# A change to a kernel

A Trainium2 kernel in raw Bass. Each change is traced through the code before it is run; then its result is given, and at the end why.

## The inputs

From the reference program:

~~~python
D_MODEL = 1024
BATCH = 1
SEQ = 2048
DEPTH = 1
CHUNK = 64
GM_BLOCK = 128
GM_HEADS = 4
GM_HEAD_DIM = 128
GM_DIM = GM_HEADS * GM_HEAD_DIM
HG_HEADS = 4
HG_DK = 128
HG_DV = 128
HG_FDIM = HG_HEADS * HG_DK
HG_IDIM = HG_HEADS * HG_DV
N_BRANCH = 2
D_FF = 2816
CONV_W = 3
EPS = 1e-6
TINY = 1e-30
LB_MAX = 0.999
IN_SIZES = (GM_DIM, GM_DIM, HG_FDIM, HG_FDIM, HG_IDIM, HG_IDIM, N_BRANCH * D_MODEL)
IN_COLS = 2 * GM_DIM + 2 * HG_FDIM + 2 * HG_IDIM + N_BRANCH * D_MODEL
kernel_name = "hybrid_gmlp_hgrn2_convffn_trunk"
_drawn_inputs = setup_inputs
def setup_inputs(seed: int = 0) -> dict:
    key = jax.random.key(seed)
    ks = jax.random.split(key, 20)
    f32 = jnp.float32
    def nrm(k, shape, scale):
        return jax.random.normal(k, shape, f32) * scale
    return {
        "x": nrm(ks[0], (BATCH, SEQ, D_MODEL), 1.0),
        "mix_norm": 1.0 + nrm(ks[1], (DEPTH, D_MODEL), 0.05),
        "w_in": nrm(ks[2], (DEPTH, D_MODEL, IN_COLS), D_MODEL ** -0.5),
        "gm_ln_g": 1.0 + nrm(ks[3], (DEPTH, GM_DIM), 0.05),
        "gm_ln_b": nrm(ks[4], (DEPTH, GM_DIM), 0.02),
        "gm_ws": nrm(ks[5], (DEPTH, GM_HEADS, GM_BLOCK, GM_BLOCK), GM_BLOCK ** -0.5),
        "gm_bs": 1.0 + nrm(ks[6], (DEPTH, GM_HEADS, GM_BLOCK), 0.1),
        "hg_lb_logits": nrm(ks[7], (DEPTH, HG_FDIM), 0.5),
        "hg_norm_g": 1.0 + nrm(ks[8], (DEPTH, HG_DV), 0.05),
        "w_br_gm": nrm(ks[9], (DEPTH, GM_DIM, D_MODEL), GM_DIM ** -0.5),
        "w_br_hg": nrm(ks[10], (DEPTH, HG_IDIM, D_MODEL), HG_IDIM ** -0.5),
        "w_out": nrm(ks[11], (DEPTH, D_MODEL, D_MODEL), D_MODEL ** -0.5),
        "ffn_norm": 1.0 + nrm(ks[12], (DEPTH, D_MODEL), 0.05),
        "w_up": nrm(ks[13], (DEPTH, D_MODEL, 2 * D_FF), D_MODEL ** -0.5),
        "conv_w": nrm(ks[14], (DEPTH, CONV_W, 2 * D_FF), CONV_W ** -0.5),
        "conv_b": nrm(ks[15], (DEPTH, 2 * D_FF), 0.02),
        "w_down": nrm(ks[16], (DEPTH, D_FF, D_MODEL), D_FF ** -0.5),
        "final_norm": 1.0 + nrm(ks[17], (D_MODEL,), 0.05),
    }
def setup_inputs(seed=0):
    import zlib
    import numpy as np
    out = dict(_drawn_inputs(seed))
    spreads = {}
    factors = {'gm_ln_g': 4.112,
     'gm_ln_b': 8.0,
     'hg_norm_g': 3.474,
     'conv_b': 4.232,
     'gm_bs': 2.955,
     'ffn_norm': 2.711}
    for name, (base, spread) in spreads.items():
        noise = np.random.default_rng([zlib.crc32(name.encode()), seed]).standard_normal(out[name].shape)
        drawn = base * np.exp(spread * noise) if base else spread * noise
        out[name] = __import__('jax').numpy.asarray(drawn.astype(out[name].dtype))
    for name, factor in factors.items():
        out[name] = (out[name] * factor).astype(out[name].dtype)
    return out
~~~

## The kernel

This version passes the check below. Parts that the changes do not touch are left out, as marked.

~~~python
import concourse.bass as bass
from concourse import mybir
F32 = mybir.dt.float32
F32R = mybir.dt.float32r
U32 = mybir.dt.uint32
ACT = mybir.ActivationFunctionType
ALU = mybir.AluOpType
P = 128
D = 1024
SEQ = 2048
TT = 512
NT = SEQ // TT
NC = TT // P
KD = D // P
NH = 4
FF = 2816
KF = FF // P
# ... lines 18 to 24 left out
U_HEAD = U_TOK + KD
# ... lines 26 to 32 left out
B_TOK = 1
B_HEAD = B_TOK + 1
# ... lines 35 to 37 left out
B_DOWN = B_UP + KF
B_TILE = B_DOWN + KD // 2 - B_TOK
# ... lines 40 to 43 left out
C_CW = C_HGN + 1
C_CB = C_CW + 3 * 2 * KF
N_PAR = C_CB + 2 * KF
class Steps:
    def __init__(self, sem, names, head_start=0):
        self.sem, self.names, self.n, self.head_start = sem, names, 0, head_start
    def did(self, name):
        assert self.names[self.n % len(self.names)] == name, (self.names[self.n % len(self.names)], name)
        self.n += 1
        return self.sem, 1
    def at(self, name, turn):
        return self.sem, turn * len(self.names) + (self.names.index(name) + 1 + self.head_start)
    def before(self, turn):
        return self.sem, turn * len(self.names) + self.head_start
def by_parity(ap):
    v = ap.rearrange("p (n a q) -> p n a q", a=2, q=P)
    return v[:, :, 0, :], v[:, :, 1, ::-1]
def parities(ap):
    v = ap.rearrange("p (a n q) -> p a n q", a=2, q=P)
    return v[:, 0, :, :], v[:, 1, :, :]
# ... lines 64 to 78 left out
def build(nc, x_t, w_units, par, masks_in, ident_in, gm_wt, ln_b, gm_bs, out):
# ... lines 80 to 90 left out
        at = top[0]
        top[0] += size
        return at
    BLK = TT * 4
# ... lines 95 to 112 left out
    lower = place("lower", [P, 4, NH])
# ... lines 114 to 118 left out
    scratch = place("scratch", [P, 8])
# ... lines 120 to 131 left out
    a_hi = place("a_hi", [P, NH, TT], F32R, arena)
    a_lo = place("a_lo", [P, NH, TT], F32R, arena + 4 * BLK)
    b_hi = place("b_hi", [P, NH, TT], F32R, arena + 8 * BLK)
    b_lo = place("b_lo", [P, NH, TT], F32R, arena + 12 * BLK)
# ... lines 136 to 139 left out
    qk, kp = place("qk", [P, TT], F32, y_at + BLK), place("kp", [P, TT], F32, y_at + 2 * BLK)
    qk_hi, qk_lo = (place(n, [P, TT], F32R, y_at + (13 + 2 * i) * BLK // 2) for i, n in enumerate(("qk_hi", "qk_lo")))
# ... lines 142 to 146 left out
    total = {}
    for s in LEVELS + [P]:
        total[s] = place(f"total{s}", [P, TT // s], F32, t_at)
# ... lines 150 to 158 left out
    og_act = place("og_act", [P, TT], F32, late)
    head_o = place("head_o", [P, TT], F32, late + BLK)
    rms_first = place("rms_first", [P, TT], F32, late + BLK)
    k_tok = place("k_tok", [P, TT], F32, late + 2 * BLK)
    scores = place("scores", [P, TT], F32, late + 3 * BLK)
# ... lines 164 to 168 left out
    sig_f, sig_nf, sig_q, sig_og = (temp(n, i) for i, n in enumerate(("sig_f", "sig_nf", "sig_q", "sig_og")))
    sq_hi, sq_lo = temp("sq_hi", 0, dt=F32R), temp("sq_lo", 2, dt=F32R)
    gm_mix, v_head = temp("gm_mix", 4), temp("v_head", 5)
    i_tok = place("i_tok", [P, NC, NH * P], F32, pool + 6 * SLOT)
    i_head = place("i_head", [P, TT])
# ... lines 174 to 188 left out
    bank = [nc.alloc_psum_tensor(f"bank{i}", [P, TT], F32) for i in range(8)]
    def sem(name):
        return nc.alloc_semaphore(name)
# ... lines 192 to 196 left out
    half_unit_in, half_hi_made = sem("half_unit_in"), sem("half_hi_made")
    back_made, sums_back = sem("back_made"), sem("sums_back")
    hx_hi_made, hx_lo_made, rms_spread = sem("hx_hi_made"), sem("hx_lo_made"), sem("rms_spread")
    raw_in = [sem("raw_in0"), sem("raw_in1")]
    hi_out = [sem("hi_out0"), sem("hi_out1")]
    lo_out = [sem("lo_out0"), sem("lo_out1")]
    both_in = [sem("both_in0"), sem("both_in1"), sem("both_in2")]
    hi_made, lo_made, unit_done = sem("hi_made"), sem("lo_made"), sem("unit_done")
# ... lines 205 to 220 stand in the diff
    out_act = Steps(sem("out_act"), ["sq0", "hi0", "sq1", "hi1"])
    out_dve = Steps(sem("out_dve"), [f"{n}{j}" for j in range(2) for n in ("f", "sum", "lo")], 1)
    ffn_pe, ffn_act = Steps(sem("ffn_pe"), ["spread"]), Steps(sem("ffn_act"), ["sum_hi", "rms"])
    ffn_dve = Steps(sem("ffn_dve"), ["sum_lo", "inv"])
    res_act = Steps(sem("res_act"), ["sq"])
    res_dve = Steps(sem("res_dve"), ["sum"], 1)
    zero_dve = Steps(sem("zero_dve"), ["scores", "sum_out", "sum_down", "sum_n"])
    first_ssq, first_diag, last_ssq, last_diag = sem("first_ssq"), sem("first_diag"), sem("last_ssq"), sem("last_diag")
    next_act, next_dve = Steps(sem("next_act"), ["sum_hi"]), Steps(sem("next_dve"), ["sum_lo"])
    norm_pe = Steps(sem("norm_pe"), ["spread"])
    norm_act = Steps(sem("norm_act"), ["rms"] + [f"hi{c}" for c in range(KD)])
    pre_act = Steps(sem("pre_act"), ["sq"])
    pre_dve = Steps(sem("pre_dve"), ["sum"], 1)
    names = ["inv", "f0"]
    for c in range(KD):
        names += ([f"f{c + 1}"] if c + 1 < KD else []) + [f"lo{c}"]
    norm_dve = Steps(sem("norm_dve"), names)
    up_tap, up_act = Steps(sem("up_tap"), ["c0", "c1"]), Steps(sem("up_act"), ["silu", "g_hi"])
    up_z = Steps(sem("up_z"), ["in0", "keep0", "in1", "keep1"])
    up_dve = Steps(sem("up_dve"), ["d0", "e0", "d1", "e1", "g", "g_lo"])
    half_done, last_add, last_sq = sem("half_done"), sem("last_add"), sem("last_sq")
    last_rms, last_inv, last_spread, last_out = sem("last_rms"), sem("last_inv"), sem("last_spread"), sem("last_out")
    HT = TT // 2
    tokens_of = [slice(n * HT, (n + 1) * HT) for n in range(2)]
    done_act, done_dve = Steps(sem("done_act"), ["sum_hi"]), Steps(sem("done_dve"), ["sum_lo"])
    fin_pe, fin_act = Steps(sem("fin_pe"), ["spread"]), Steps(sem("fin_act"), ["rms"])
    fin_dve = Steps(sem("fin_dve"), ["inv"] + [f"o{c}" for c in range(KD)], 1)
# ... lines 248 to 250 left out
    def par_dyn(c, i):
        return params[:, bass.ds(c + i, 1)]
    mask_of, at = {0: masks[:, 0:TT]}, TT
# ... lines 254 to 276 left out
    def _(sp):
        def load_raw(u):
            src = w_units[(u + KD // 2) % KD if u < U_HEAD else u]
            if u == 0:
                sp.dma_start(raw[0][:, 0:NC, :], src[:, 0:NC, :]).then_inc(half_unit_in, 16)
                sp.dma_start(raw[0][:, NC:KD, :], src[:, NC:KD, :]).then_inc(raw_in[0], 16)
# ... lines 283 to 380 left out
    def _(act):
# ... lines 382 to 396 left out
        def norm_rms(turn):
            if turn == 0:
                act.wait_ge(first_ssq, 1)
                act.activation(tok_n[:, 0, :], bank[5][:, 0:NC + 2], ACT.Sqrt, bias=eps[:, 0:1],
                               scale=1.0 / D).then_inc(*norm_act.did("rms"))
                return
            act.wait_ge(*norm_pe.at("spread", turn))
            act.activation(rms_next[:, :], bank[7][:, :], ACT.Sqrt, bias=eps[:, 0:1],
                           scale=1.0 / D).then_inc(*norm_act.did("rms"))
# ... lines 406 to 410 left out
        act.activation(lower[:, 1, :], lower[:, 0, :], ACT.Exp).then_inc(pro_act, 1)
        for j in range(2):
            act.sem_inc(evac[j], 1)
        def first_hi(c):
            act.wait_ge(x_first_in[c], 16)
            act.activation(hx_hi[:, c, :], x_in[:, c, :], ACT.Copy, scale=par_col(C_MIXN + c)).then_inc(hx_hi_made, 1)
        def first_weights(j):
            act.wait_ge(raw_in[j], 16)
            act.activation(w_hi[j], raw[j][:, :, :], ACT.Copy).then_inc(hi_made, 1)
        first_hi(0)
        act.wait_ge(half_unit_in, 16)
        act.activation(w_hi[0][:, 0:NC, :], raw[0][:, 0:NC, :], ACT.Copy).then_inc(half_hi_made, 1)
        act.wait_ge(raw_in[0], 16)
        act.activation(w_hi[0][:, NC:KD, :], raw[0][:, NC:KD, :], ACT.Copy).then_inc(hi_made, 1)
# ... lines 425 to 434 left out
        def final_rms(turn):
            act.wait_ge(*fin_pe.at("spread", turn))
            act.activation(rms_done[:, :], bank[5][:, :], ACT.Sqrt, bias=eps[:, 0:1],
                           scale=1.0 / D).then_inc(*fin_act.did("rms"))
        for t in range(0, NT):
            if t:
                act.wait_ge(*res_dve.before(t * KD))
                act.activation(r_hi[:, :], sum_r[:, :], ACT.Copy).then_inc(*done_act.did("sum_hi"))
            for u in range(4):
# ... lines 444 to 446 left out
                if t == 0:
# ... lines 448 to 457 left out
                    if u == 3:
                        act.wait_ge(*norm_pe.at("spread", 0))
                        act.activation(rms_first[:, :], bank[7][:, :], ACT.Copy).then_inc(rms_spread, 1)
                        act.wait_ge(*norm_dve.at("inv", 0))
            def by_rms(c):
                return tok_n[:, 1, c:c + 1] if t == 0 else 1.0
            for c in range(NC):
                freed = (evac[V_BANKS[c]], 1) if c >= 2 else tok_act.did(f"v{c}")
                act.activation(v_tok[:, c, :], bank[V_BANKS[c]][:, :], ACT.Gelu, scale=by_rms(c)).then_inc(*freed)
            for u in range(4, 8):
                if t == 0:
                    norm_hi(0, 2 * (u - 4), 2 * (u - 4) + 2)
                unit_behind(t, U_TOK + u)
            for c in range(NC):
                act.activation(i_tok[:, c, :], bank[4 + c][:, :], ACT.Copy,
                               scale=by_rms((0, 2, NC, NC + 1)[c])).then_inc(*tok_act.did(f"i{c}"))
# ... lines 474 to 479 stand in the diff
                act.wait_ge(*tok_act.at(f"i{NC - 1}", t))
                act.activation(blocks(i_head[:, :], P), i_tok[:, :, bass.ts(h, P)],
                               ACT.Copy).then_inc(*head_act.did("i_head"))
# ... lines 483 to 488 stand in the diff
                act.activation(qk_hi[:, :], qk[:, :], ACT.Copy).then_inc(*head_act.did("qk_hi"))
                unit_behind(t, U_HEAD + 2, u)
                if h == 0 and t:
                    act.wait_ge(out_sent, t * 16 * KD)
                act.activation(gate_a_head[:, h, :], bank[0][:, :], ACT.Sigmoid).then_inc(evac[0], 1)
                unit_behind(t, U_HEAD + 3, u)
                act.activation(sig_og[:, :], bank[1][:, :], ACT.Sigmoid).then_inc(*head_act.did("sig_og"))
# ... lines 496 to 502 stand in the diff
                act.activation(head_o[:, :], bank[4][:, :], ACT.Square).then_inc(*head_act.did("o_sq"))
                act.wait_ge(*head_act.at("o_sq", it))
                act.activation(sq_hi[:, :], head_o[:, :], ACT.Copy).then_inc(*head_act.did("sq_hi"))
# ... lines 506 to 511 stand in the diff
                unit_behind(t, U_MIX + 4 * p + 1)
                act.activation(gate_b[NH + p], bank[1][:, :], ACT.Sigmoid).then_inc(evac[1], 1)
                for j in range(2):
                    unit_behind(t, U_MIX + 4 * p + 2 + j)
            for p in range(0, KD // 2):
                it = t * (KD // 2) + p
                for j in range(2):
                    unit_behind(t, U_OUT + j, p * 2)
                    act.wait_ge(evac[j], t * B_TILE + p + (B_OUT + 1))
# ... lines 521 to 527 left out
                    act.activation(h_hi[:, p * 2 + j, :], h_f32[j][:, :], ACT.Copy).then_inc(*out_act.did(f"hi{j}"))
            act.wait_ge(*out_dve.before((t + 1) * (KD // 2)))
            act.activation(r_hi[:, :], sum_r[:, :], ACT.Copy).then_inc(*ffn_act.did("sum_hi"))
            unit_behind(t, U_UP)
            act.wait_ge(*ffn_pe.at("spread", t))
            act.activation(rms_inv[:, :], bank[5][:, :], ACT.Sqrt, bias=eps[:, 0:1],
                           scale=1.0 / D).then_inc(*ffn_act.did("rms"))
            def last_tap(f, j):
                act.wait_ge(evac[j], t * B_TILE + f + (B_UP + 1))
                if j == 0 and f:
                    act.wait_ge(*up_act.at("silu", t * KF + f - 1))
                act.activation(conv[j][:, :], z[j][:, 2:TT + 2], ACT.Identity, bias=par_col(C_CB + f + j * KF),
                               scale=par_col(C_CW + 4 * KF + f + j * KF)).then_inc(*up_tap.did(f"c{j}"))
# ... lines 541 to 543 left out
            def g_upper(f):
                act.wait_ge(*up_dve.at("g", t * KF + f))
                act.activation(g_hi[:, f, :], g_f32[:, :], ACT.Copy).then_inc(*up_act.did("g_hi"))
# ... lines 547 to 557 left out
            for p in range(KD // 2):
                for j in range(2):
                    if (t, p, j) == (NT - 1, KD // 2 - 1, 1):
                        continue
                    for part in range(3):
                        unit_behind(t, U_DOWN + 6 * p + 3 * j + part)
                        if t + 1 == NT:
                            continue
# ... lines 566 to 568 left out
                        if p == 1 and j == 1 and part == 2:
                            act.wait_ge(*pre_dve.before((t + 1) * KD + KD))
                            act.activation(n_hi[:, :], sum_n[:, :], ACT.Copy).then_inc(*next_act.did("sum_hi"))
# ... lines 572 to 580 left out
        for n in range(2):
# ... lines 582 to 584 left out
            act.activation(tok_r[:, 0, 2 * n:2 * n + 2], bank[4 + n][:, 0:2], ACT.Sqrt, bias=eps[:, 0:1],
                           scale=1.0 / D).then_inc(last_rms, 1)
    @block.vector
    def _(dve):
# ... lines 589 to 641 left out
        def first_lo(c):
            dve.wait_ge(hx_hi_made, c + 1)
            dve.scalar_tensor_tensor(out=hx_lo[:, c, :], in0=x_in[:, c, :], scalar=par_col(C_MIXN + c),
                                     in1=hx_hi[:, c, :].bitcast(F32), op0=ALU.mult,
                                     op1=ALU.subtract).then_inc(hx_lo_made, 1)
        def backwards(hi, lo):
            for dst, src in ((back_hi, hi), (back_lo, lo)):
                v = src[:, :, :].bitcast(F32).rearrange("p k (n a q) -> p k n a q", a=2, q=P)
                dve.tensor_copy(dst[:, :, :, :], v[:, :, :, 1, ::-1]).then_inc(back_made, 1)
# ... lines 651 to 656 left out
        dve.tensor_copy(blocks(sum_r[:, 0:TT // 2], P), by_parity(sum_n[:, :])[1]).then_inc(sums_back, 1)
# ... lines 658 to 663 left out
        def final_out(turn):
            dve.wait_ge(*done_act.at("sum_hi", turn))
            dve.tensor_tensor(r_lo[:, :], sum_r[:, :], r_hi[:, :].bitcast(F32), ALU.subtract).then_inc(*done_dve.did("sum_lo"))
# ... lines 667 to 669 left out
            dve.reciprocal(rms_done[:, :], rms_done[:, :]).then_inc(*fin_dve.did("inv"))
            dve.wait_ge(*fin_dve.at("inv", turn))
            for c in range(KD):
                dve.scalar_tensor_tensor(out=res[:, c, :], in0=res[:, c, :], scalar=par_col(C_FINN + c),
                                         in1=rms_done[:, :], op0=ALU.mult,
                                         op1=ALU.mult).then_inc(*fin_dve.did(f"o{c}"))
        for t in range(0, NT):
            dve.memset(scores[:, :], 0.0).then_inc(*zero_dve.did("scores"))
            if t:
                final_out(t - 1)
            for c in range(NC):
                if c < 2:
                    dve.wait_ge(*tok_act.at(f"v{c}", t))
                else:
                    dve.wait_ge(evac[V_BANKS[c]], t * B_TILE + B_HEAD)
                dve.bn_stats(out=stats[:, c, :], in_=v_tok[:, c, :]).then_inc(*ln_dve.did(f"bn{c}"))
            if t == 0:
                dve.wait_ge(consts_in, N_CONST)
                dve.wait_ge(pro_pe, 1)
                dve.tensor_tensor(gm_b[:, :, :], blocks(bank[3][:, :], P), blocks(bs_row[:, :], P),
                                  ALU.add).then_inc(pro_dve, 1)
# ... lines 691 to 693 left out
            dve.memset(scratch[:, 0:1], 0.0)
            for c in range(NC):
                dve.bn_aggr(out=moments[:, c, :], in_=stats[:, c, :]).then_inc(*ln_dve.did(f"ag{c}"))
            dve.wait_ge(*ln_act.at("std", t))
            dve.reciprocal(spreads[:, 1, :], spreads[:, 0, :]).then_inc(*ln_dve.did("inv"))
            def weights_lo(u):
                if t:
                    return
                dve.wait_ge(lo_made, u)
                dve.wait_ge(hi_made, u + 1)
# ... lines 704 to 709 stand in the diff
                next_lo = U_HEAD + 6 * h + 2
# ... lines 711 to 725 stand in the diff
                for n, (sig, q) in enumerate(zip(by_parity(sig_q[:, :]), by_parity(bank[1][:, :]))):
                    op = dve.tensor_tensor(parities(q0[:, :])[n], sig, q, ALU.mult)
                op.then_inc(evac[1], 1)
                then("floor")
                dve.wait_ge(evac[1], used + 1)
                dve.tensor_tensor(qk[:, :], q0[:, :], kp[:, :], ALU.mult).then_inc(*head_dve.did("qk"))
                dve.tensor_tensor(qp[:, :], q0[:, :], total[1][:, :], ALU.mult).then_inc(*head_dve.did("qp1"))
                then("qp1")
                def queries(s):
                    return q_right[s][:, :].rearrange("p (a n s) -> p a n s", a=2, s=s)
                dve.tensor_copy(queries(1), half_of(qp[:, :], 1, True)).then_inc(*head_dve.did("qr1"))
                weights_lo(next_lo + 1)
                for s in LEVELS:
                    if s > 1:
                        then(f"t{s}")
                    if s == 16:
                        weights_lo(next_lo + 2)
                    t_l, t_r = (half_of(total[s][:, :], 1, n)[:, :, :, 0] for n in (False, True))
                    if s == 16:
                        dve.wait_ge(*head_act.at("qk_hi", it))
                        dve.tensor_tensor(qk_lo[:, :], qk[:, :], qk_hi[:, :].bitcast(F32),
                                          ALU.subtract).then_inc(*head_dve.did("qk_lo"))
                    k_l = interleaved(k_first[s][:, :], s)
                    dve.tensor_copy(k_l, half_of(kp[:, :], s, False)).then_inc(*head_dve.did(f"kc{s}"))
                    then(f"kc{s}")
                    dve.tensor_tensor(half_of(kp[:, :], s, False), k_l, spread(t_r, s),
                                      ALU.mult).then_inc(*head_dve.did(f"kl{2 * s}"))
                    dve.tensor_tensor(total[2 * s][:, :].rearrange("p (a n) -> p a n", a=2), t_l, t_r,
                                      ALU.mult).then_inc(*head_dve.did(f"t{2 * s}"))
                for s in LEVELS:
                    q_r = half_of(qp[:, :], s, True)
                    t_l = half_of(total[s][:, :], 1, False)[:, :, :, 0]
                    if s > 1:
                        then(f"qp{s}")
                        dve.tensor_copy(queries(s), q_r).then_inc(*head_dve.did(f"qr{s}"))
                    if s == 16:
                        dve.wait_ge(*head_act.at("sig_og", it))
                        dve.tensor_tensor(og_act[:, :], sig_og[:, :], bank[1][:, :], ALU.mult).then_inc(evac[1], 1)
                        weights_lo(next_lo + 3)
                    then(f"qr{s}")
                    dve.tensor_tensor(q_r, queries(s), spread(t_l, s), ALU.mult).then_inc(*head_dve.did(f"qp{2 * s}"))
                dve.wait_ge(*ln_dve.at("inv", t))
                for c in range(NC):
                    dve.tensor_scalar(v_head[:, c * P:(c + 1) * P], v_tok[:, c, bass.ts(h, P)], moments[:, c, 0:1],
                                      spreads[:, 1, c:c + 1], ALU.subtract, ALU.mult).then_inc(*head_dve.did(f"vh{c}"))
                for n, (s, made, before) in enumerate(((1, "s1", f"vh{NC - 1}"), (0, "s1", "m1"), (2, "s2_4", "m0"),
                                                       (4, "s2_4", "m2"), (8, "s8_16", "m4"), (16, "s8_16", "m8"),
                                                       (32, "s32_64", "m16"), (64, "s32_64", "m32"))):
                    dve.wait_ge(*zero_dve.at("scores", t))
                    dve.wait_ge(*head_pe.at(made, it))
                    then(before)
                    dve.memset(scratch[:, n:n + 1], 0.0)
                    if s:
                        dve.copy_predicated(half_of(scores[:, :], s, True),
                                            mask_of[s].rearrange("p (a n s) -> p a n s", a=2, s=s),
                                            level_out(s).rearrange("p (a n s) -> p a n s", a=2, s=s)).then_inc(*head_dve.did(f"m{s}"))
                    else:
                        dve.copy_predicated(scores[:, :], mask_of[0], bank[4][:, :]).then_inc(*head_dve.did("m0"))
                dve.tensor_copy(state[:, 0, :], carry[:, h, :]).then_inc(*head_dve.did("st0"))
                weights_lo(next_lo + 4)
# ... lines 786 to 791 stand in the diff
                                             op1=ALU.add).then_inc(*head_dve.did(f"st{c + 1}"))
                dve.wait_ge(*head_pe.at("mix", it))
                dve.scalar_tensor_tensor(out=blocks(gm_mix[:, :], P), in0=blocks(bank[3][:, :], P),
                                         scalar=par_dyn(C_LNG, h),
                                         in1=gm_b[:, bass.ds(h, 1), :].broadcast_to([P, NC, P]),
                                         op0=ALU.mult, op1=ALU.add).then_inc(*head_dve.did("mix"))
                dve.wait_ge(*head_act.at("sq_hi", it))
                dve.tensor_tensor(sq_lo[:, :], head_o[:, :], sq_hi[:, :].bitcast(F32),
                                  ALU.subtract).then_inc(*head_dve.did("sq_lo"))
                then("mix")
# ... lines 802 to 814 stand in the diff
                for n, o in enumerate(parities(head_o[:, :])):
                    og = og_act[:, :].rearrange("p (n a q) -> p n a q", a=2, q=P)[:, :, n, :]
# ... lines 817 to 827 stand in the diff
                def then(name):
                    dve.wait_ge(*mix_dve.at(name, t * (KD // 2) + p))
                if c >= NH:
                    dve.wait_ge(evac[1], t * B_TILE + (B_MIX + c - NH + 1))
                dve.wait_ge(unit_done, t * UNITS + (U_MIX + 4 * p + 2 + j + 1))
                dve.tensor_tensor(br_b[:, :], gate_b[c], bank[4 + j][:, :],
                                  ALU.mult).then_inc(*mix_dve.did(f"b{j}"))
                dve.tensor_tensor(br_a[:, :], gate_a[c], bank[6 + j][:, :],
                                  ALU.mult).then_inc(*mix_dve.did(f"a{j}"))
                then(f"a{j}")
                dve.tensor_tensor(y_f32[:, :], br_a[:, :], br_b[:, :], ALU.add).then_inc(*mix_dve.did(f"y{j}"))
                then(f"y{j}")
                dve.tensor_copy(y_hi[:, c, :], y_f32[:, :]).then_inc(*mix_dve.did(f"y_hi{j}"))
                then(f"y_hi{j}")
                dve.tensor_tensor(y_lo[:, c, :], y_f32[:, :], y_hi[:, c, :].bitcast(F32),
                                  ALU.subtract).then_inc(*mix_dve.did(f"y_lo{j}"))
            dve.memset(sum_r[:, :], 0.0).then_inc(*zero_dve.did("sum_out"))
            for p in range(0, KD // 2):
# ... lines 846 to 848 left out
                for j in range(2):
                    c = p * 2 + j
                    dve.wait_ge(unit_done, t * UNITS + p * 2 + (U_OUT + j + 1))
                    dve.tensor_tensor(res[:, c, :], res[:, c, :], bank[j][:, :], ALU.add).then_inc(evac[j], 1)
                    dve.wait_ge(evac[j], t * B_TILE + p + (B_OUT + 1))
                    dve.wait_ge(*out_dve.before(it))
                    dve.tensor_scalar(h_f32[j][:, :], res[:, c, :], par_dyn(C_FFNN + j, p * 2), None,
                                      ALU.mult).then_inc(*out_dve.did(f"f{j}"))
# ... lines 857 to 859 left out
                    dve.tensor_tensor(sum_r[:, :], sum_r[:, :], sq_r[:, :], ALU.add).then_inc(*out_dve.did(f"sum{j}"))
                    dve.wait_ge(*out_act.at(f"hi{j}", it))
                    dve.tensor_tensor(h_lo[:, c, :], h_f32[j][:, :], h_hi[:, c, :].bitcast(F32),
                                      ALU.subtract).then_inc(*out_dve.did(f"lo{j}"))
            dve.wait_ge(*out_dve.before((t + 1) * (KD // 2)))
            dve.wait_ge(*ffn_act.at("sum_hi", t))
            dve.tensor_tensor(r_lo[:, :], sum_r[:, :], r_hi[:, :].bitcast(F32), ALU.subtract).then_inc(*ffn_dve.did("sum_lo"))
            dve.wait_ge(*ffn_act.at("rms", t))
            dve.reciprocal(rms_inv[:, :], rms_inv[:, :]).then_inc(*ffn_dve.did("inv"))
            def column(f, j):
                it, col = t * KF + f, t * (2 * KF) + f + j * KF
                dve.wait_ge(unit_done, t * UNITS + f * 2 + (U_UP + j + 1))
                dve.wait_ge(*ffn_dve.at("inv", t))
                if it:
                    dve.wait_ge(*up_dve.at(f"e{j}", it - 1))
                dve.tensor_tensor(z[j][:, 2:TT + 2], bank[2 * (f % 2) + j][:, :], rms_inv[:, :], ALU.mult).then_inc(evac[j], 1)
                dve.tensor_scalar(z[j][:, 0:2], halo[:, col, :], 1.0, None, ALU.mult).then_inc(*up_z.did(f"in{j}"))
                dve.wait_ge(evac[j], t * B_TILE + f + (B_UP + 1))
                dve.tensor_scalar(halo[:, col + 2 * KF, :], z[j][:, TT:TT + 2], 1.0, None,
                                  ALU.mult).then_inc(*up_z.did(f"keep{j}"))
            def taps(f, j):
# ... lines 881 to 883 left out
                for tap, name in ((1, "d"), (0, "e")):
                    if tap == 0:
                        dve.wait_ge(*up_dve.at(f"d{j}", it))
                    dve.scalar_tensor_tensor(out=conv[j][:, :], in0=z[j][:, tap:TT + tap],
                                             scalar=par_col(C_CW + 2 * KF * tap + f + j * KF), in1=conv[j][:, :],
                                             op0=ALU.mult, op1=ALU.add).then_inc(*up_dve.did(f"{name}{j}"))
# ... lines 890 to 963 left out
    def _(pe):
        def products(t, u, i, dst, rhs_hi, rhs_lo, n, first=True, last=True, off=0, ready=None, done=True,
# ... lines 966 to 968 left out
            if ready is None:
                weights_here(pe, t, u, False)
                for k in range(n):
                    pe.matmul(dst, w_hi[slot][:, off + k, :], rhs_hi(k), start=first and k == 0, stop=False)
                    pe.matmul(dst, w_hi[slot][:, off + k, :], rhs_lo(k), start=False, stop=False)
# ... lines 974 to 977 left out
                for k in range(n):
                    mm = pe.matmul(dst, w_lo[slot][:, off + k, :], rhs_hi(k), start=False, stop=last and k == n - 1)
            else:
                weights_here(pe, t, u, True)
                for k in range(n):
                    pe.wait_ge(*ready[0](k))
                    pe.matmul(dst, w_hi[slot][:, off + k, :], rhs_hi(k), start=first and k == 0, stop=False)
                    pe.matmul(dst, w_lo[slot][:, off + k, :], rhs_hi(k), start=False, stop=False)
                    pe.wait_ge(*ready[1](k))
                    mm = pe.matmul(dst, w_hi[slot][:, off + k, :], rhs_lo(k), start=False, stop=last and k == n - 1)
            if done:
                mm.then_inc(unit_done, 1)
        def from_h(t, u, i, b, uses, ready=None, to=None, within=None, of=None):
            pe.wait_ge(evac[b], uses)
            products(t, u, i, bank[b if to is None else to][:, :], lambda k: h_hi[:, k, :], lambda k: h_lo[:, k, :], KD, ready=ready,
                     within=within, of=of)
        def token_sums(dst, sums):
            for c in range(NC):
                mm = pe.matmul(dst[:, c:c + 1], sums[:, c * P:(c + 1) * P], ones[:, 0:1], start=True, stop=True)
            return mm
        def norm_spread(dst, diag, made, pe_steps):
            pe.wait_ge(made, 1)
            pe.matmul(dst[:, :], ones[:, :], diag[:, :], start=True, stop=True).then_inc(*pe_steps.did("spread"))
        def sums_spread(dst, hi, lo, made, pe_steps):
            pe.wait_ge(*made)
            pe.matmul(dst[:, :], ones_r[:, :], hi[:, :], start=True, stop=False)
            pe.matmul(dst[:, :], ones_r[:, :], lo[:, :], start=False, stop=True).then_inc(*pe_steps.did("spread"))
# ... lines 1005 to 1008 left out
        def for_tokens(t, n, dst, is_v):
# ... lines 1010 to 1014 left out
            for k in range(2 * n, 2 * n + 2):
                cols = slice((k % 2) * NC, (k % 2 + 1) * NC)
                w = [w_hi[slot][:, cols, :], w_lo[slot][:, cols, :]]
                if is_v:
                    pe.wait_ge(*norm_act.at(f"hi{k}", t))
                    pe.wait_ge(*norm_dve.at(f"lo{k}", t))
                for c in range(NC):
                    hi, lo = (columns(*of, k, c, is_v) for of in ((h_hi, back_hi), (h_lo, back_lo)))
                    if is_v and k == 0 and c >= 2:
                        pe.wait_ge(evac[V_BANKS[c]], t * B_TILE + B_TOK)
                    pe.matmul(dst[c][:, :], hi, w[0], start=k == 0, stop=False)
# ... lines 1026 to 1033 stand in the diff
            for pair in range(NC // 2):
                dst, q_r = (ap.rearrange("p (a n) -> p a n", a=2)[:, :, pair * P // 2:(pair + 1) * P // 2]
                            for ap in (level_out(s), q_right[s][:, :]))
                mm = pe.matmul(dst, k_first[s][:, pair * P:(pair + 1) * P], q_r, start=True, stop=True)
            return mm
        def for_first_tokens(n, dst, is_v):
            slot, n4 = slot_of(0, U_TOK + n), n % 4
            if n:
                weights_here(pe, 0, U_TOK + n, False)
# ... lines 1043 to 1046 left out
            for lower in range(2):
                if lower:
                    weights_here(pe, 0, U_TOK + n, True)
                for k in range(2 * n4, 2 * n4 + 2):
                    cols = slice((k % 2) * NC, (k % 2 + 1) * NC)
                    if n == 0 and k == 1:
                        weights_here(pe, 0, U_TOK, False)
                    if is_v and not lower:
                        pe.wait_ge(hx_hi_made, k + 1)
                        pe.wait_ge(hx_lo_made, k + 1)
                    for c in range(NC):
                        hi, lo = (columns(*of, k, c, is_v) for of in ((hx_hi, back_hi), (hx_lo, back_lo)))
                        if lower:
                            mm = pe.matmul(dst[c][:, :], hi, w_lo[slot][:, cols, :], start=False, stop=k == KD - 1)
                            continue
                        if is_v and k == 0 and c >= 2:
                            pe.wait_ge(evac[V_BANKS[c]], B_TOK)
                        if n == 4 and k == 0 and c == NC - 1:
                            pe.wait_ge(rms_spread, 1)
                        pe.matmul(dst[c][:, :], hi, w_hi[slot][:, cols, :], start=k == 0, stop=False)
                        pe.matmul(dst[c][:, :], lo, w_hi[slot][:, cols, :], start=False, stop=False)
            mm.then_inc(unit_done, 1)
# ... lines 1069 to 1071 left out
        for t in range(0, NT):
            for n in range(4):
                if t == 0:
                    for_first_tokens(n, [bank[b] for b in V_BANKS], True)
                    if n == 2:
# ... lines 1077 to 1079 left out
                        for c in range(NC // 2):
                            mm = pe.matmul(bank[5][:, NC + c:NC + c + 1], sum_r[:, c * P:(c + 1) * P], ones[:, 0:1],
                                           start=True, stop=True)
                        mm.then_inc(first_ssq, 1)
                    if n == 3:
                        norm_spread(bank[7], diag_n, first_diag, norm_pe)
                    continue
# ... lines 1087 to 1096 left out
            if t == 0:
                pe.wait_ge(pro_pool, 3)
                for h in range(NH):
                    mm = pe.matmul(bank[3][:, h * P:(h + 1) * P], lnb_row[:, h * P:(h + 1) * P], gm_w[:, h, :],
                                   start=True, stop=True)
                mm.then_inc(pro_pe, 1)
                pe.wait_ge(*norm_act.at(f"hi{KD - 1}", 0))
                pe.wait_ge(*norm_dve.at(f"lo{KD - 1}", 0))
            def o_sum(h):
                pe.wait_ge(*head_act.at("sq_hi", t * NH + h))
                pe.matmul(bank[5][:, :], ones_r[:, :], sq_hi[:, :], start=True, stop=False)
                pe.wait_ge(*head_dve.at("sq_lo", t * NH + h))
                pe.matmul(bank[5][:, :], ones_r[:, :], sq_lo[:, :], start=False, stop=True).then_inc(*head_pe.did("o_sum"))
            for h in range(0, NH):
                it = t * NH + h
                u = h * 6
                used = t * B_TILE + h * 3 + B_HEAD
                from_h(t, U_HEAD, u, 0, used, within=o_sum if h else None, of=h - 1)
                from_h(t, U_HEAD + 1, u, 1, used)
                from_h(t, U_HEAD + 2, u, 0, used + 1)
# ... lines 1117 to 1122 stand in the diff
                pe.matmul(bank[4][:, :], ones_r[:, :], qk_hi[:, :], start=True, stop=False)
                pe.wait_ge(*head_dve.at("qk_lo", it))
# ... lines 1125 to 1131 stand in the diff
                    pe.wait_ge(*head_dve.at(f"qr{b}", it))
                    level(b).then_inc(*head_pe.did(f"s{a}_{b}"))
                from_h(t, U_HEAD + 5, u, 1, used + 2)
# ... lines 1135 to 1147 stand in the diff
                for c in range(NC):
                    cols = slice(c * P, (c + 1) * P)
                    mm = pe.matmul(bank[3][:, cols], v_head[:, cols], gm_w[:, h, :], start=True, stop=True)
                mm.then_inc(*head_pe.did("mix"))
            def gates(u, uses):
                for j in range(2):
                    from_h(t, U_MIX + j, u, j, uses, within=o_sum if u == 0 and j == 0 else None, of=NH - 1)
            def branches(j, u):
                products(t, U_MIX + 2 + j, u, bank[4 + j][:, :], lambda k: b_hi[:, k, :],
                         lambda k: b_lo[:, k, :], NH, done=False)
# ... lines 1158 to 1164 stand in the diff
                gates(p * 4, t * B_TILE + p + B_MIX)
                for j in range(2):
                    pe.wait_ge(*mix_dve.at(f"a{j}", t * (KD // 2) + p - 1))
                    branches(j, p * 4)
            def project(i, uses, ready=None):
                for j in range(2):
                    pe.wait_ge(evac[j], uses)
                    products(t, U_OUT + j, i, bank[j][:, :], lambda k: y_hi[:, k, :], lambda k: y_lo[:, k, :], KD,
                             ready=ready if j == 0 else None)
            project(0, t * B_TILE + B_OUT, (lambda k: mix_dve.at(f"y_hi{k % 2}", t * (KD // 2) + k // 2),
                                            lambda k: mix_dve.at(f"y_lo{k % 2}", t * (KD // 2) + k // 2)))
            for p in range(1, KD // 2):
                project(p * 2, t * B_TILE + p + B_OUT)
            def pair(k):
                return t * (KD // 2) + k // 2
            from_h(t, U_UP, 0, 0, t * B_TILE + B_UP, (lambda k: out_act.at(f"hi{k % 2}", pair(k)),
                                                      lambda k: out_dve.at(f"lo{k % 2}", pair(k))))
            sums_spread(bank[5], r_hi, r_lo, ffn_dve.at("sum_lo", t), ffn_pe)
            pe.wait_ge(evac[1], t * B_TILE + B_UP)
# ... lines 1184 to 1187 left out
            for f in range(1, KF):
                for j in range(2):
                    from_h(t, U_UP + j, f * 2, j, t * B_TILE + (f - 1) + B_UP, to=2 * (f % 2) + j)
# ... lines 1191 to 1199 left out
            for c in range(KD - (t == NT - 1)):
                pe.wait_ge(evac[c % 2], t * B_TILE + (B_DOWN + c // 2 - (c < 2)))
                down(c, 0, up_dve.at("g_lo", t * KF + (KF - 1)) if c == 0 else None)
                if c == 4 and t + 1 < NT:
                    sums_spread(bank[7], n_hi, n_lo, next_dve.at("sum_lo", t), norm_pe)
        def last_sums(n):
            pe.wait_ge(*res_dve.before(NT * KD - 1))
            pe.wait_ge(last_sq, n + 1)
            for c in range(2):
                at = slice((2 * n + c) * P, (2 * n + c + 1) * P)
                pe.matmul(bank[4 + n][:, c:c + 1], sum_r[:, at], ones[:, 0:1], start=True, stop=False)
                mm = pe.matmul(bank[4 + n][:, c:c + 1], sq_r[:, at], ones[:, 0:1], start=False, stop=True)
            mm.then_inc(last_ssq, 1)
# ... lines 1213 to 1215 left out
        pe.wait_ge(evac[1], (NT - 1) * B_TILE + (B_DOWN + KD // 2 - 1))
        for n in range(2):
            for part in range(3):
                u, a, b = U_DOWN + 3 * (KD - 1) + part, DOWN_SPLIT[part], DOWN_SPLIT[part + 1]
                slot = slot_of(NT - 1, u)
                weights_here(pe, NT - 1, u, True)
# ... lines 1222 to 1224 left out
                for k in range(b - a):
                    mm = pe.matmul(bank[1 + n][:, 0:HT], w_lo[slot][:, k, :], g_hi[:, a + k, tokens_of[n]], start=False,
# ... lines 1227 to 1240 left out
def _units(inputs):
    import numpy as np
    def unit(w, col, k0=0, k1=None):
# ... lines 1244 to 1250 left out
    for at in (i_at, v_at):
# ... lines 1252 to 1286 left out
def kernel(**inputs):
# ... lines 1288 to 1294 left out
    for at, a in ((C_MIXN, inputs["mix_norm"][0]), (C_FFNN, inputs["ffn_norm"][0]), (C_FINN, inputs["final_norm"]),
                  (C_LB, inputs["hg_lb_logits"][0]), (C_LNG, inputs["gm_ln_g"][0]), (C_HGN, inputs["hg_norm_g"][0]),
                  (C_CW, inputs["conv_w"][0]), (C_CB, inputs["conv_b"][0])):
        cols = _columns(a)
# ... lines 1299 to 1317 left out
~~~

## The check

Each version is built for the chip and then run in the instruction-level simulator with its race detector on. The run must end, and the outputs must be finite and agree with the reference within bounds. A version can fail by a data race, a semaphore race, a deadlock, NaN or inf, wrong values, a read of memory that it has not written, or a refusal by the build. The simulator fills memory that was never written with NaN and refuses most reads of bytes that still belong to an earlier tile.

## Change 1, to the kernel above

~~~diff
--- before.py
+++ after.py
@@ -205,16 +205,17 @@
     evac = [sem("evac0"), sem("evac1")]
     N_CONST = 16 * 3
     tok_act = Steps(sem("tok_act"), ["v0", "v1"] + [f"i{c}" for c in range(NC)])
-    head_act = Steps(sem("head_act"), ["i_head", "sig_f", "sig_q", "qk_hi", "sig_og", "k_tok", "o_sq", "sq_hi", "o_rms"])
+    head_act = Steps(sem("head_act"), ["i_head", "sig_f", "forget", "k", "sig_q", "qk_hi", "sig_og", "k_tok", "o_sq", "sq_hi", "o_rms", "a_hi"])
     head_pe = Steps(sem("head_pe"), ["s1", "k_tok", "s2_4", "s8_16", "s32_64", "update", "o", "mix", "o_sum"])
-    names = ["forget", "floor", "qk", "qp1", "qr1"]
+    names = ["floor", "qk", "qp1", "qr1"]
     for s in LEVELS:
         names += (["qk_lo"] if s == 16 else []) + [f"kc{s}", f"kl{2 * s}", f"t{2 * s}"]
     for s in LEVELS:
         names += ([f"qr{s}"] if s > 1 else []) + [f"qp{2 * s}"]
-    head_dve = Steps(sem("head_dve"), ["k"] + names + [f"vh{c}" for c in range(NC)]
+    head_dve = Steps(sem("head_dve"), names + [f"vh{c}" for c in range(NC)]
                      + ["m1", "m0", "m2", "m4", "m8", "m16", "m32", "m64", "st0", "st1", "st2", "st3", "st4",
-                        "mix", "sq_lo", "a", "a_hi", "a_lo", "inv", "unit", "b", "b_hi", "b_lo"])
+                        "mix", "sq_lo", "a", "inv", "a_lo", "unit", "b"])
+    b_act, b_dve = Steps(sem("b_act"), ["b_hi"]), Steps(sem("b_dve"), ["b_lo"])
     ln_dve = Steps(sem("ln_dve"), [f"bn{c}" for c in range(NC)] + [f"ag{c}" for c in range(NC)] + ["inv"])
     ln_act = Steps(sem("ln_act"), ["std"])
     mix_dve = Steps(sem("mix_dve"), [f"{n}{j}" for j in range(2) for n in ("b", "a", "y", "y_hi", "y_lo")], 1)
@@ -474,6 +475,9 @@
             act.wait_ge(*ln_dve.at(f"ag{NC - 1}", t))
             act.activation(spreads[:, 0, :], moments[:, :, 1], ACT.Sqrt, bias=eps[:, 0:1]).then_inc(*ln_act.did("std"))
             act.wait_ge(pro_dve, 8)
+            def b_upper(h):
+                act.wait_ge(*head_dve.at("b", t * NH + h))
+                act.activation(b_hi[:, h, :], og_act[:, :], ACT.Copy).then_inc(*b_act.did("b_hi"))
             for h in range(0, NH):
                 it = t * NH + h
                 u = h * 6
@@ -483,6 +487,17 @@
                 unit_behind(t, U_HEAD, u)
                 act.activation(sig_f[:, :], bank[0][:, :], ACT.Sigmoid).then_inc(*head_act.did("sig_f"))
                 act.activation(sig_nf[:, :], bank[0][:, :], ACT.Sigmoid, scale=-1.0).then_inc(evac[0], 1)
+                keep = lower[:, 3, bass.ds(h, 1)]
+                act.wait_ge(*head_act.at("sig_f", it))
+                for dst, src in zip(parities(total[1][:, :]), by_parity(sig_f[:, :])):
+                    op = act.activation(dst, src, ACT.Identity, bias=lower[:, 2, bass.ds(h, 1)], scale=keep)
+                op.then_inc(*head_act.did("forget"))
+                act.wait_ge(evac[0], t * B_TILE + h * 3 + B_HEAD + 1)
+                for dst, src in zip(parities(kp[:, :]), by_parity(sig_nf[:, :])):
+                    op = act.activation(dst, src, ACT.Copy, scale=keep)
+                op.then_inc(*head_act.did("k"))
+                if h:
+                    b_upper(h - 1)
                 unit_behind(t, U_HEAD + 1, u)
                 act.activation(sig_q[:, :], bank[1][:, :], ACT.Sigmoid).then_inc(*head_act.did("sig_q"))
                 act.wait_ge(*head_dve.at("qk", it))
@@ -496,7 +511,8 @@
                 unit_behind(t, U_HEAD + 4, u)
                 act.activation(gate_b_head[:, h, :], bank[0][:, :], ACT.Sigmoid).then_inc(evac[0], 1)
                 act.wait_ge(*head_pe.at("k_tok", it))
-                act.activation(k_tok[:, :], bank[2][:, :], ACT.Copy).then_inc(*head_act.did("k_tok"))
+                tokens = (NC - (t == NT - 1)) * P
+                act.activation(k_tok[:, 0:tokens], bank[2][:, 0:tokens], ACT.Copy).then_inc(*head_act.did("k_tok"))
                 unit_behind(t, U_HEAD + 5, u)
                 act.activation(u_act[:, h, :], bank[1][:, :], ACT.Gelu).then_inc(evac[1], 1)
                 act.wait_ge(*head_pe.at("o", it))
@@ -506,6 +522,9 @@
                 act.wait_ge(*head_pe.at("o_sum", it))
                 act.activation(head_o[:, :], bank[5][:, :], ACT.Sqrt, bias=eps[:, 0:1],
                                scale=1.0 / P).then_inc(*head_act.did("o_rms"))
+                act.wait_ge(*head_dve.at("a", it))
+                act.activation(a_hi[:, h, :], gm_mix[:, :], ACT.Copy).then_inc(*head_act.did("a_hi"))
+            b_upper(NH - 1)
             for p in range(KD // 2):
                 unit_behind(t, U_MIX + 4 * p)
                 act.activation(gate_a[NH + p], bank[0][:, :], ACT.Sigmoid).then_inc(evac[0], 1)
@@ -704,6 +723,10 @@
                 dve.wait_ge(lo_out[u % 2], 16 * (u // 2))
                 dve.tensor_tensor(w_lo[u % 2], raw[u % 2][:, :, :], w_hi[u % 2].bitcast(F32),
                                   ALU.subtract).then_inc(lo_made, 1)
+            def b_lower(h):
+                dve.wait_ge(*b_act.at("b_hi", t * NH + h))
+                dve.tensor_tensor(b_lo[:, h, :], og_act[:, :], b_hi[:, h, :].bitcast(F32),
+                                  ALU.subtract).then_inc(*b_dve.did("b_lo"))
             for h in range(0, NH):
                 it = t * NH + h
                 used = t * B_TILE + h * 3 + B_HEAD
@@ -711,15 +734,7 @@
                 keep = lower[:, 3, bass.ds(h, 1)]
                 def then(name):
                     dve.wait_ge(*head_dve.at(name, it))
-                dve.wait_ge(evac[0], used + 1)
-                for dst, src in zip(parities(kp[:, :]), by_parity(sig_nf[:, :])):
-                    op = dve.tensor_scalar(dst, src, keep, None, ALU.mult)
-                op.then_inc(*head_dve.did("k"))
-                dve.wait_ge(*head_act.at("sig_f", it))
-                for dst, src in zip(parities(total[1][:, :]), by_parity(sig_f[:, :])):
-                    op = dve.tensor_scalar(dst, src, keep, lower[:, 2, bass.ds(h, 1)], ALU.mult, ALU.add)
-                op.then_inc(*head_dve.did("forget"))
-                then("forget")
+                dve.wait_ge(*head_act.at("forget", it))
                 dve.tensor_scalar(total[1][:, :], total[1][:, :], TINY, None, ALU.max).then_inc(*head_dve.did("floor"))
                 weights_lo(next_lo)
                 dve.wait_ge(*head_act.at("sig_q", it))
@@ -786,6 +801,9 @@
                 dve.wait_ge(*head_pe.at("update", it))
                 for c in range(NC):
                     then(f"st{c}")
+                    if (t, c) == (NT - 1, NC - 1):
+                        dve.memset(scratch[:, 0:1], 0.0).then_inc(*head_dve.did(f"st{c + 1}"))
+                        continue
                     dve.scalar_tensor_tensor(out=state[:, c + 1, :] if c + 1 < NC else carry[:, h, :],
                                              in0=state[:, c, :], scalar=total[P][:, lain(c):lain(c) + 1],
                                              in1=bank[2][:, lain(c) * P:(lain(c) + 1) * P], op0=ALU.mult,
@@ -802,13 +820,12 @@
                 dve.wait_ge(evac[1], used + 3)
                 dve.tensor_tensor(gm_mix[:, :], gm_mix[:, :], u_act[:, h, :], ALU.mult).then_inc(*head_dve.did("a"))
                 then("a")
-                dve.tensor_scalar(a_hi[:, h, :], gm_mix[:, :], 1.0, None, ALU.mult).then_inc(*head_dve.did("a_hi"))
-                then("a_hi")
-                dve.tensor_tensor(a_lo[:, h, :], gm_mix[:, :], a_hi[:, h, :].bitcast(F32),
-                                  ALU.subtract).then_inc(*head_dve.did("a_lo"))
                 weights_lo(next_lo + 5)
                 dve.wait_ge(*head_act.at("o_rms", it))
                 dve.reciprocal(head_o[:, :], head_o[:, :]).then_inc(*head_dve.did("inv"))
+                dve.wait_ge(*head_act.at("a_hi", it))
+                dve.tensor_tensor(a_lo[:, h, :], gm_mix[:, :], a_hi[:, h, :].bitcast(F32),
+                                  ALU.subtract).then_inc(*head_dve.did("a_lo"))
                 then("inv")
                 dve.tensor_tensor(head_o[:, :], head_o[:, :], bank[4][:, :], ALU.mult).then_inc(*head_dve.did("unit"))
                 then("unit")
@@ -817,11 +834,7 @@
                     op = dve.scalar_tensor_tensor(out=og, in0=o[:, :, ::-1] if n else o, scalar=par_col(C_HGN), in1=og,
                                                   op0=ALU.mult, op1=ALU.mult)
                 op.then_inc(*head_dve.did("b"))
-                then("b")
-                dve.tensor_scalar(b_hi[:, h, :], og_act[:, :], 1.0, None, ALU.mult).then_inc(*head_dve.did("b_hi"))
-                then("b_hi")
-                dve.tensor_tensor(b_lo[:, h, :], og_act[:, :], b_hi[:, h, :].bitcast(F32),
-                                  ALU.subtract).then_inc(*head_dve.did("b_lo"))
+            b_lower(NH - 1)
             dve.wait_ge(evac[0], t * B_TILE + B_MIX)
             for c in range(KD):
                 p, j = c // 2, c % 2
@@ -1026,8 +1039,8 @@
                     pe.matmul(dst[c][:, :], hi, w[1], start=False, stop=False)
                     mm = pe.matmul(dst[c][:, :], lo, w[0], start=False, stop=k == KD - 1)
             mm.then_inc(unit_done, 1)
-        def flip(dst, src):
-            for c in range(NC):
+        def flip(dst, src, chunks):
+            for c in range(chunks):
                 mm = pe.transpose(dst[:, c * P:(c + 1) * P], src[:, c * P:(c + 1) * P], ident[:, :])
             return mm
         def level(s):
@@ -1117,6 +1130,7 @@
                 from_h(t, U_HEAD + 3, u, 1, used + 1)
                 pe.wait_ge(*tok_act.at(f"i{NC - 1}", t))
                 pe.wait_ge(*head_dve.at("qr1", it))
+                pe.wait_ge(*head_act.at("k", it))
                 pe.wait_ge(*head_dve.at("kc1", it))
                 level(1)
                 pe.wait_ge(*head_act.at("qk_hi", it))
@@ -1125,7 +1139,7 @@
                 pe.matmul(bank[4][:, :], ones_r[:, :], qk_lo[:, :], start=False, stop=True).then_inc(*head_pe.did("s1"))
                 from_h(t, U_HEAD + 4, u, 0, used + 2)
                 pe.wait_ge(*head_dve.at(f"kl{P}", it))
-                flip(bank[2], kp).then_inc(*head_pe.did("k_tok"))
+                flip(bank[2], kp, NC - (t == NT - 1)).then_inc(*head_pe.did("k_tok"))
                 for a, b in ((2, 4), (8, 16), (32, 64)):
                     pe.wait_ge(*head_dve.at(f"qr{a}", it))
                     level(a)
@@ -1135,13 +1149,16 @@
                 pe.wait_ge(*head_dve.at("m64", it))
                 pe.wait_ge(*head_act.at("k_tok", it))
                 pe.wait_ge(*head_act.at("i_head", it))
-                for c in range(NC):
+                for c in range(NC - (t == NT - 1)):
                     cols = slice(c * P, (c + 1) * P)
                     mm = pe.matmul(bank[2][:, cols], k_tok[:, cols], i_head[:, cols], start=True, stop=True)
                 mm.then_inc(*head_pe.did("update"))
                 for c in range(NC):
                     cols = slice(lain(c) * P, (lain(c) + 1) * P)
-                    pe.matmul(bank[4][:, cols], i_head[:, cols], scores[:, cols], start=True, stop=False)
+                    none_yet = t == 0 and c == 0
+                    mm = pe.matmul(bank[4][:, cols], i_head[:, cols], scores[:, cols], start=True, stop=none_yet)
+                    if none_yet:
+                        continue
                     pe.wait_ge(*head_dve.at(f"st{c}", it))
                     mm = pe.matmul(bank[4][:, cols], state[:, c, :], qp[:, cols], start=False, stop=True)
                 mm.then_inc(*head_pe.did("o"))
@@ -1158,7 +1175,7 @@
                 products(t, U_MIX + 2 + j, u, bank[6 + j][:, :], lambda k: a_hi[:, k, :],
                          lambda k: a_lo[:, k, :], NH, off=NH)
             gates(0, t * B_TILE + B_MIX)
-            pe.wait_ge(*head_dve.at("b_lo", t * NH + (NH - 1)))
+            pe.wait_ge(*b_dve.at("b_lo", t * NH + (NH - 1)))
             for j in range(2):
                 branches(j, 0)
             for p in range(1, KD // 2):
~~~

### Trace

1. Hunks in order.
   - Semaphore tables: `forget`, `k` and `a_hi` move to `head_act`; `k`, `forget`, `a_hi`, `b_hi`, `b_lo` leave `head_dve`; `inv` precedes `a_lo`; new `b_act` and `b_dve` have one name each.
   - Scalar engine: `b_upper` is defined (`og_act` to `b_hi`); `total[1]` and `kp` are written in the head loop; `b_upper(h - 1)` is called if `h`; the `k_tok` copy is shortened on the last tile; `a_hi` is written from `gm_mix`; `b_upper(NH - 1)` follows the loop.
   - Vector engine: `b_lower` is defined (`og_act`, `b_hi` to `b_lo`); the `kp`/`total[1]` writes are removed; the last state step becomes a memset of `scratch`; the `a_hi` write is removed and `a_lo` moved; the `b_hi`/`b_lo` block is replaced by `b_lower(NH - 1)` after the loop.
   - Tensor engine: `flip` takes a chunk count; a wait for `k` is added; update matmuls are shortened on the last tile; the state matmul is skipped for `t == 0, c == 0`; the wait before `branches` moves to `b_dve`.

2. Do the `did` calls follow the new tables? The scalar engine issues i_head, sig_f, forget, k, sig_q, qk_hi, sig_og, k_tok, o_sq, sq_hi, o_rms, a_hi: twelve names in table order. The vector engine's printed tail issues mix, sq_lo, a, inv, a_lo, unit, b, which also matches. `b_act` and `b_dve` have a single name, so their assertion holds however many times they are called. That means the builder's assertion cannot detect a missing call on either of them.

3. Is the new `forget`/`k` production ordered? `act.wait_ge(*head_act.at("sig_f", it))` covers the same-engine read of `sig_f`. `sig_nf` increments `evac[0]`, and the wait is `t * B_TILE + h * 3 + B_HEAD + 1`, the value that the removed vector code called `used + 1`. The operands are SBUF fp32 tensors with `[P, 1]` scale and bias from `lower`, inputs that the Trainium skill's ScalarE page describes for an ACTIVATE. `parities` and `by_parity` are used as before.

4. Do readers of `kp` and `total[1]` wait for the new writer? The floor waits for `forget`. `qk` reads `kp` after the wait for `sig_q`, a later count of the same `head_act` semaphore than `k`. Tensor `level(1)` has `pe.wait_ge(*head_act.at("k", it))`. Could the scalar engine overwrite `kp` for head h+1 while head h still uses it? Its last steps in head h wait for `o_sum` and for `a`. The vector engine issues `a` after the levels and state steps, and head h's `k_tok` flip had to finish before the scalar `k_tok` copy. That closes.

5. Does the shortened last tile read anything missing? At t = 3 the flip and copy cover columns 0 to 383, and the update loop covers c = 0, 1, 2. State steps c = 0..2 read `lain(c)` columns of bank 2. By `parities` (even blocks first), the four chunks lie as 0, 2, 1, 3, if the left-out `lain` is that map, so chunk 3 is the unused one. `st4` at t = 3 is replaced by a memset that still increments. The tensor engine waits only up to `st3`.

6. Is the skipped matmul at t = 0, c = 0 sound? `stop=none_yet` closes that column group with the scores product alone. The dropped term is `state[:, 0, :]`, copied from `carry`; its initial value stands in left-out lines, and a zero carry before the first tile makes the term vanish. For c = 1 to 3 `mm` is reassigned, so the `o` increment rides on the last matmul.

7. `a_hi` and `a_lo`: the scalar engine waits for `a`, writes `a_hi`, and increments. The vector engine waits `head_act.at("a_hi", it)` before `a_lo`. For a cycle: `a_hi` sits behind `o_rms` on the scalar engine, which needs `sq_lo`, issued by the vector engine before `a`. The vector `inv` needs only `o_rms`. No cycle appears. The next head's `mix` write of `gm_mix` comes after the `a_lo` that waited for `a_hi`.

8. `b_upper`: calls happen at h = 1, 2, 3 with arguments 0, 1, 2, then once with 3. That gives four `b_act` increments per tile. At t = 0 `b_act` reaches 4. Each waits for `head_dve.at("b", ...)`, which the vector engine increments once per head. Is `og_act` overwritten too early? For head h+1 the vector engine writes `og_act` after `head_act.at("sig_og", it)`, and the scalar engine issues `sig_og` after `b_upper(h)`; its queue is strict FIFO by the Trainium skill's PSUM page. That closes for `b_upper`.

9. `b_lower`: how many calls happen per tile? The definition stands before `for h in range(0, NH):`. Inside that loop, the changed hunks add the wait for `forget`, the `st` memset, and the moved `a_lo`; none calls `b_lower`. The name is new, so an unchanged left-out line cannot call it. The hunk offsets agree as well: +19 before the definition, +23 after it, +15 after the removed `k`/`forget` block, +18, +17, then +13. No added line is hidden between hunks. The only call is `b_lower(NH - 1)` after the loop. So `b_lo[:, 0..2, :]` is never written.

10. Count at t = 0: `b_lower(3)` waits for `b_act` at `0 * 4 + 3`, value 4, which is reached. It then makes the first `did("b_lo")`, so `b_dve` = 1. The tensor engine runs `gates(0, ...)` and then `pe.wait_ge(*b_dve.at("b_lo", t * NH + (NH - 1)))`. With one name and no head start, `at` gives `3 * 1 + (0 + 1 + 0)` = 4. The semaphore holds 1 and needs 4.

11. Can `b_dve` grow further? The next increment is the vector engine's `b_lower(NH - 1)` at t = 1. Before that, in tile 0's mixing loop, c = 0, it executes `dve.wait_ge(unit_done, t * UNITS + (U_MIX + 4 * p + 2 + j + 1))`, which needs the `branches(0, 0)` product. That product is behind the tensor engine's wait. The scalar engine also stops, at `unit_behind(t, U_MIX + 4 * p + 2 + j)` or soon after. Nothing else increments `b_dve`, so the wait is permanent.

12. Does an earlier failure outrank it? The unwritten `b_lo` heads are read only by `branches`, which never starts, so no NaN or unwritten read comes first. Steps 3 to 8 left no unordered access in the printed lines of tile 0. The aliasing offsets of `kp`, `total[1]` and `og_act` are partly left out, which leaves a small residue.

13. Forecast: tile 0 should stop on the tensor engine at the `b_dve` wait for 4 while the count stands at 1, on every schedule. The vector engine in turn waits on `unit_done`. The result is a deadlock, ahead of any wrong value from the missing `b_lo` for heads 0 to 2.

Verdict before the run: it deadlocks (chance of passing: 3 in 100).

### Result

The version deadlocked.

~~~text
DeadlockException: Deadlock detected!
simulate(): machine quiescent with 17 timeline(s) still parked — deadlock:
  core 0 I-12548: parked on SemWait { wait: SyncWait { sync_type: semaphore, id: 143, ant_name: Some("b_dve"), wait_mode: sem_ge_imm, wait_value: Some(4), wait_reg: None }, receive_overhead_ns: 12 }
  core 0 I-2007: parked on SemWait { wait: SyncWait { sync_type: semaphore, id: 133, ant_name: Some("hi_made"), wait_mode: sem_ge_imm, wait_value: Some(37), wait_reg: None }, receive_overhead_ns: 8 }
  core 0 I-2469: parked on SemWait { wait: SyncWait { sync_type: semaphore, id: 135, ant_name: Some("unit_done"), wait_mode: sem_ge_imm, wait_value: Some(35), wait_reg: None }, receive_overhead_ns: 4 }
  core 0 I-386: parked on SemWait { wait: SyncWait { sync_type: semaphore, id: 133, ant_name: Some("hi_made"), wait_mode: sem_ge_imm, wait_value: Some(37), wait_reg: None }, receive_overhead_ns: 0 }
  core 0 I-5608: parked on SemWait { wait: SyncWait { sync_type: semaphore, id: 135, ant_name: Some("unit_done"), wait_mode: sem_ge_imm, wait_value: Some(35), wait_reg: None }, receive_overhead_ns: 7 }
[cut]
~~~

## Trying a fix

Steps 9 to 11 found it: the tensor engine parks on `b_dve` for 4 while tile 0 gives 1, and other engines park on `unit_done` 35 and `hi_made` 37. The repair supplies `b_lower(h - 1)` in the vector head loop, before `og_act` is rewritten; lowering the count would leave `b_lo` unwritten.

~~~diff
--- before.py
+++ after.py
@@ -738,4 +738,6 @@
                 dve.tensor_scalar(total[1][:, :], total[1][:, :], TINY, None, ALU.max).then_inc(*head_dve.did("floor"))
                 weights_lo(next_lo)
+                if h:
+                    b_lower(h - 1)
                 dve.wait_ge(*head_act.at("sig_q", it))
                 for n, (sig, q) in enumerate(zip(by_parity(sig_q[:, :]), by_parity(bank[1][:, :]))):
~~~

Three calls in the loop and one after it give four `b_dve` steps per tile. Each new wait needs only `b_upper(h - 1)`, which the scalar engine reaches after `k` and before `sig_q`, so no cycle forms, and `og_act` is still intact. The remaining risk is a hidden race: `kp` and `total[1]` changed writer and share addresses with buffers in left-out lines. Chance of passing: 85 in 100.

The patched version passed the check.

The run confirms that four `b_lower` calls per tile meet the awaited count and that no hidden fault stops the simulator; the patched version was not run on a chip. The patch cures the fault and gives up no part of the change. The call could also stand later in the head loop, before the `og_act` write at `s == 16`. That `kp` and `total[1]` share addresses with other buffers was a guess at left-out lines.

## Why change 1 failed

The code decides this case: a wait passes only when its semaphore reaches the awaited count. Before the change, `b_lo` was a name of `head_dve`, made by the vector engine inside each head. Its assertion demanded the step in every head, and the count awaited for the last head included the earlier ones. With one name in `b_dve`, neither the table nor the assertion asks for the missing calls.

A chip would hang as well (not run): the Trainium skill's debugging page names unsatisfiable semaphore waits as a cause of hangs.

The trace in hindsight. The forecast was right, and by the true cause. Steps 9 and 10 decided it. Recounted, the hunk offsets in step 9, the four `b_act` increments in step 8 and the `at` values in step 10 all hold.

The result settles that nothing in tile 0 stopped the run before the `b_dve` wait. Steps 5 and 6 rested on left-out lines (`lain`, the initial `carry`), and step 12 left the aliasing of `kp`, `total[1]` and `og_act` open. The patched version keeps those lines and passes in the simulator. The unwritten `b_lo` heads that step 9 named are written there.

To carry over. When a per-head step is moved into a helper with its own one-name semaphore, count the helper's calls per tile against the awaited value; the `did` assertion cannot notice a missing call when there is only one name.
